# A change to a kernel

A Trainium2 kernel in raw Bass. Each change is traced through the code before it is run; then its result is given, and at the end why.

## The inputs

From the reference program:

~~~python
D_MODEL = 1024
BATCH = 1
SEQ = 256
DEPTH = 2
CHUNK = 128
A_GROUPS = 4
A_GROUP_DIM = 128
A_WIDTH = A_GROUPS * A_GROUP_DIM
B_HEADS = 4
B_HEAD_DIM = 128
B_WIDTH = B_HEADS * B_HEAD_DIM
B_ROT = B_HEAD_DIM // 4
IDX_HEADS = 4
IDX_DIM = 64
IDX_ROT = IDX_DIM // 4
TOPK_MAX = 256
Q_BLOCK = 128
C_WIDTH = 512
CONV_WIDTH = 3
N_BRANCH = 3
D_IN = 2 * A_WIDTH + 3 * B_WIDTH + IDX_HEADS * IDX_DIM + IDX_DIM + IDX_HEADS + 3 * C_WIDTH + N_BRANCH * D_MODEL
N_GROUPS = 4
EXP_PER_GROUP = 8
N_EXPERTS = N_GROUPS * EXP_PER_GROUP
TOP_K_EXP = 2
D_FF_EXPERT = 512
MOE_BLOCK = 128
ROPE_THETA = 500000.0
EPS = 1e-6
NEG = -1e30
kernel_name = "hybrid_gmlp_dsa_shortconv_hiermoe"
_drawn_inputs = setup_inputs
def setup_inputs(seed: int = 0) -> dict:
    key = jax.random.key(seed)
    ks = jax.random.split(key, 20)
    f32 = jnp.float32
    nrm = lambda k, shape, scale: jax.random.normal(k, shape, f32) * scale
    return {
        "x": nrm(ks[0], (BATCH, SEQ, D_MODEL), 1.0),
        "positions": jnp.broadcast_to(jnp.arange(SEQ, dtype=jnp.int32), (BATCH, SEQ)),
        "norm_mix_g": 1.0 + nrm(ks[1], (DEPTH, D_MODEL), 0.02),
        "norm_ffn_g": 1.0 + nrm(ks[2], (DEPTH, D_MODEL), 0.02),
        "norm_final_g": 1.0 + nrm(ks[3], (D_MODEL,), 0.02),
        "w_in": nrm(ks[4], (DEPTH, D_MODEL, D_IN), D_MODEL ** -0.5),
        "gmlp_ws": nrm(ks[5], (DEPTH, A_GROUPS, CHUNK, CHUNK), CHUNK ** -0.5),
        "gmlp_b": 1.0 + nrm(ks[6], (DEPTH, A_GROUPS, CHUNK), 0.02),
        "conv_w": nrm(ks[7], (DEPTH, CONV_WIDTH, C_WIDTH), CONV_WIDTH ** -0.5),
        "w_proj_a": nrm(ks[8], (DEPTH, A_WIDTH, D_MODEL), A_WIDTH ** -0.5),
        "w_proj_b": nrm(ks[9], (DEPTH, B_WIDTH, D_MODEL), B_WIDTH ** -0.5),
        "w_proj_c": nrm(ks[10], (DEPTH, C_WIDTH, D_MODEL), C_WIDTH ** -0.5),
        "w_out": nrm(ks[11], (DEPTH, D_MODEL, D_MODEL), D_MODEL ** -0.5),
        "router_group_w": nrm(ks[12], (DEPTH, D_MODEL, N_GROUPS), D_MODEL ** -0.5),
        "router_group_b": nrm(ks[13], (DEPTH, N_GROUPS), 0.01),
        "router_expert_w": nrm(ks[14], (DEPTH, D_MODEL, N_EXPERTS), D_MODEL ** -0.5),
        "router_expert_b": nrm(ks[15], (DEPTH, N_EXPERTS), 0.01),
        "expert_w_gate": nrm(ks[16], (DEPTH, N_EXPERTS, D_MODEL, D_FF_EXPERT), D_MODEL ** -0.5),
        "expert_w_up": nrm(ks[17], (DEPTH, N_EXPERTS, D_MODEL, D_FF_EXPERT), D_MODEL ** -0.5),
        "expert_w_down": nrm(ks[18], (DEPTH, N_EXPERTS, D_FF_EXPERT, D_MODEL), D_FF_EXPERT ** -0.5),
    }
def setup_inputs(seed=0):
    import zlib
    import numpy as np
    out = dict(_drawn_inputs(seed))
    spreads = {}
    factors = {'norm_final_g': 3.0, 'gmlp_b': 3.575, 'router_group_b': 6.879, 'router_expert_b': 5.078}
    for name, (base, spread) in spreads.items():
        noise = np.random.default_rng([zlib.crc32(name.encode()), seed]).standard_normal(out[name].shape)
        drawn = base * np.exp(spread * noise) if base else spread * noise
        out[name] = __import__('jax').numpy.asarray(drawn.astype(out[name].dtype))
    for name, factor in factors.items():
        out[name] = (out[name] * factor).astype(out[name].dtype)
    return out
~~~

## The kernel

This version passes the check below. Parts that the changes do not touch are left out, as marked.

~~~python
from contextlib import ExitStack
import numpy as np
import concourse.bass as bass
from concourse import mybir
P = 128
ALU = mybir.AluOpType
ACT = mybir.ActivationFunctionType
AX = mybir.AxisListType
F32 = mybir.dt.float32
F32R = mybir.dt.float32r
I32 = mybir.dt.int32
U32 = mybir.dt.uint32
# ... lines 13 to 21 left out
def build_trunk(nc, x_in, positions, norm_mix_g, norm_ffn_g, norm_final_g, w_in, gmlp_ws, gmlp_b, conv_w,
                w_proj_a, w_proj_b, w_proj_c, w_out, router_group_w, router_group_b,
                router_expert_w, router_expert_b, expert_w_gate, expert_w_up, expert_w_down, out):
    _, S, D = x_in.shape
    DEPTH, _, D_IN = w_in.shape
    NT = S // P
    KC = D // P
    HEADS, HD = 4, P
# ... lines 30 to 34 left out
    CONV = conv_w.shape[1]
    NG = router_group_w.shape[2]
    NE = router_expert_w.shape[2]
    EPG = NE // NG
    FF = expert_w_gate.shape[3]
    FC = FF // P
# ... lines 41 to 51 left out
    N_ROUTE = NG + NE
# ... lines 53 to 63 left out
    G_QI, G_Q, G_K, G_V, G_VA, G_U, G_CX, G_CC, G_CB = range(9)
# ... lines 65 to 69 left out
    def out_of(half):
        return "out", half
    STEPS = list(range(9))
    for half in range(2):
        STEPS += [gate_of(b, half) for b in BRANCHES] + [proj_of(b, half) for b in BRANCHES]
    STEPS += [out_of(0), out_of(1)]
    RESULT = {step: n for n, step in enumerate(STEPS)}
    N_RESULTS = len(STEPS)
# ... lines 78 to 90 left out
    RAW0, RAWS = 12, 6
# ... lines 92 to 112 left out
    with ExitStack() as ctx:
        place = {}
        def sb(name, shape, dt=F32):
            place[name] = -(-nc.sbuf_base // 32) * 32, shape
            return ctx.enter_context(nc.sbuf_tensor(name, shape, dt))
# ... lines 118 to 122 left out
        def sem(name):
            return ctx.enter_context(nc.semaphore(name))
        psA, psB, psC, psD = psum("psA"), psum("psB"), psum("psC"), psum("psD")
# ... lines 126 to 130 left out
        xn = sb("xn", [P, NT * D])
        hT = sb("hT", [P, KC, S])
# ... lines 133 to 194 left out
        gfin = hT[:, :, :].rearrange("p c s -> p (c s)")[:, 0:D]
        ident = sb("ident", [P, P])
        before = sb("before", [P, P])
        ones = sb("ones", [P, P])
        before_r = sb("before_r", [P, P], F32R)
        ones_r = sb("ones_r", [P, P], F32R)
        causal = sb("causal", [P, S])
# ... lines 202 to 209 stand in the diff
        g_ffn = sb("g_ffn", [P, KC])
        rg_all = sb("rg_all", [P, DEPTH, KC, NG])
        re_all = sb("re_all", [P, DEPTH, KC, NE])
        rgb_all = sb("rgb_all", [P, DEPTH, NG])
        reb_all = sb("reb_all", [P, DEPTH, NE])
        r_w = sb("r_w", [P, KC, N_ROUTE])
        r_b = sb("r_b", [P, N_ROUTE])
# ... lines 217 to 248 left out
        def part(n):
# ... lines 250 to 276 left out
        staged = [sem(f"staged{s}") for s in range(RAWS)]
        x_landed = sem("x_landed")
        pos_landed = sem("pos_landed")
        rows_landed = sem("rows_landed")
        router_landed = sem("router_landed")
# ... lines 282 to 290 left out
        hT_ps = sem("hT_ps")
# ... lines 292 to 297 left out
        logit_ps = sem("logit_ps")
        pT_ps = sem("pT_ps")
# ... lines 300 to 305 stand in the diff
        selT_ps = sem("selT_ps")
        hidT_ps = sem("hidT_ps")
# ... lines 308 to 310 left out
        xn_act = sem("xn_act")
        hT_act = sem("hT_act")
# ... lines 313 to 320 left out
        kT_act = sem("kT_act")
        exp_act = sem("exp_act")
# ... lines 323 to 328 stand in the diff
        silu_act = sem("silu_act")
        hidT_act = sem("hidT_act")
# ... lines 331 to 336 left out
        layer_params = sem("layer_params")
        inv_dve = sem("inv_dve")
        rstd_dve = sem("rstd_dve")
        xn_dve = sem("xn_dve")
        hT_dve = sem("hT_dve")
# ... lines 342 to 344 left out
        dve_out = sem("dve_out")
# ... lines 346 to 350 left out
        probs = sem("probs")
        v_normed = sem("v_normed")
# ... lines 353 to 358 stand in the diff
        over_known = sem("over_known")
        sel_ready = sem("sel_ready")
# ... lines 361 to 366 left out
        on_act = [n for n, step in enumerate(STEPS) if n <= G_U or is_gate(step)]
        on_dve = [n for n in range(N_RESULTS) if n not in on_act]
# ... lines 369 to 371 left out
        def wait_used(eng, l, i):
            if i in HALF_USES:
                eng.wait_ge(half_used, l * len(HALF_USES) + HALF_USES.index(i) + 1)
            else:
                eng.wait_ge(mixed, l * N_RESULTS + RESULT[USES[i][0]] + 1)
# ... lines 377 to 384 left out
        def sync_program(sp):
            with nc.allow_non_contiguous_dma(reason="256 positions"):
                sp.dma_start(pos_i[:, :], positions.rearrange("a (t p) -> p (a t)", p=P)).then_inc(pos_landed, 16)
# ... lines 388 to 394 stand in the diff
                def load(src, s, words, done_sem):
                    dst = slot(s, words)
                    if len(src.shape) == 3:
                        dst = dst.rearrange("p (c n) -> p c n", c=src.shape[1])
                    sp.dma_start(dst, src).then_inc(done_sem, 16)
                def load_mix(i):
                    if i >= RAWS:
                        wait_used(sp, l, i - RAWS)
                    elif l:
                        sp.wait_ge(pair_freed, ((l - 1) * MAIN_PAIRS + LAST - 1) * STAGES
# ... lines 405 to 416 left out
                    src = w.rearrange("l (c p) n -> l p c n", p=P)[l:l + 1, :, 4 * half:4 * half + 4, col:col + n]
                    load(src.rearrange("l p c n -> p (l c) n"), raw_slot(i), 4 * n, staged[raw_slot(i) - RAW0])
                def load_part(p, experts, s):
                    k, j = p // QB, p % QB
                    e = experts[j]
                    if k < 4:
                        w = (expert_w_gate, expert_w_up)[k % 2]
                        src = w.rearrange("l e (p c) n -> (l e) p (c n)", c=KC)[
                            bass.ds(e, 1), :, SLOT * (k // 2):SLOT * (k // 2 + 1)]
                    else:
                        src = expert_w_down.rearrange("l e (p c) n -> (l e) p (c n)", c=FC)[
                            bass.ds(e, 1), :, SLOT * (k - 4):SLOT * (k - 3)]
                    load(src.rearrange("e p n -> (e p) n"), s, SLOT, landed[s])
# ... lines 430 to 432 left out
                def load_ahead(s):
                    if l:
                        sp.wait_ge(pair_freed, done * STAGES)
# ... lines 436 to 441 stand in the diff
                        sp.dma_start(ws_raw[:, :, :], gmlp_ws.rearrange("l g t s -> l t g s")[
                            l:l + 1].rearrange("l t g s -> t (l g) s")).then_inc(ws_landed, 16)
                        sp.dma_start(bs_all[:, :], gmlp_b.rearrange("l g t -> l (g t)")[
                            l:l + 1].to_broadcast([P, WB])).then_inc(ws_landed, 16)
                    if USES[i] in ((G_CC, 0), (G_CB, 0)):
                        load_ahead((G_CC, G_CB).index(USES[i][0]))
                    if USES[i][1] == 0 and USES[i][0] in [gate_of(b, 1) for b in BRANCHES]:
                        if USES[i][0][1] == BRANCHES[0]:
                            sp.wait_ge(yaT_done, l + 1)
                            sp.wait_ge(pT_ps, l * 2 + 2)
                            sp.wait_ge(dve_out, l * len(on_dve) + 1 + on_dve.index(G_CB))
                        load_ahead(EARLY_AT + BRANCHES.index(USES[i][0][1]))
                def load_raw(i):
                    wait_used(sp, l, i)
                    load_main(raw_slot(i))
                def load_high(i):
                    wait_used(sp, l, i)
                    load_main(high_slot(i))
                load_raw(MIX_SLOTS - 6)
                sp.wait_ge(merged_done, l * 2 + 2)
# ... lines 462 to 464 left out
                sp.wait_ge(merged_ps, l * 2 + 2)
# ... lines 466 to 469 left out
                for n in range(SLOTS, MAIN_SLOTS):
                    i, p = (n - SLOTS) // PAIR_SLOTS, (n - SLOTS) % PAIR_SLOTS
                    if p % QB == 0:
                        sp.wait_ge(pair_freed, (done + i) * STAGES + p // QB + 1)
                        alone(sp)
                    load_main(n)
                sp.wait_ge(pairs_known, l + 2)
                sp.wait_ge(over_known, l + 1)
                alone(sp)
                over_next = sp.value_load(pairs_i[0:1, bass.ds(l + 1, 1)], min_val=0, max_val=(l + 1) * OVER_BLOCKS // QB)
                end = over_next + (l + 1) * MAIN_PAIRS
                with sp.If(over_next > over):
                    with sp.Fori(0, nc.s_assert_within(over_next - over, 0, OVER_BLOCKS // QB)) as i:
                        experts = [sp.value_load(over_i[0:1, bass.ds(i * QB + j, 1)], min_val=0, max_val=NE - 1)
                                   for j in range(QB)]
                        for p in range(PAIR_SLOTS):
                            if p % QB == 0:
# ... lines 487 to 508 stand in the diff
            gp.memset(ident[:, :], 0.0).then_inc(zeroed, 1)
            gp.memset(before[:, :], 0.0).then_inc(zeroed, 1)
# ... lines 511 to 528 left out
            for l in range(DEPTH):
                pool.wait_ge(wsT_act, l + 1)
                alone(pool)
                gp.affine_select(out=wsT[:, :, :], in_=wsT[:, :, :], compare_op=ALU.is_ge, fill=0.0, base=0,
# ... lines 533 to 539 stand in the diff
            def sqrt_table():
                sc.activation(spare[:, :], ones[:, 0:1], ACT.Sqrt)
            for l in range(DEPTH):
                over = over_next if l else 0
                start = over + l * MAIN_PAIRS
                def even_bank(ps, b, dst, gain):
                    for c in range(2):
                        ins = sc.activation(dst[:, 2 * b + c, :], ps[:, b % 2, c * S:(c + 1) * S], ACT.Copy,
                                            scale=gain[:, 2 * b + c:2 * b + c + 1])
                    ins.then_inc(hT_act, 1)
                def mixing_norm():
# ... lines 551 to 553 left out
                    sc.activation(xn[:, 0:D], x[:, 0, :], ACT.Square, accum_out=ss[:, 0:1]).then_inc(ss_act, 1)
                    root_of(0)
                    high(unit_slots(0)[0])
                    act.wait_ge(rstd_dve, l * 2 + 1)
                    sc.activation(xn[:, 0:D], x[:, 0, :], ACT.Copy, scale=rstd[:, 0:1]).then_inc(xn_act, 1)
# ... lines 559 to 576 stand in the diff
                                            x[:, t, :].rearrange("p (q c) -> p c q", c=KC), ACT.Copy, scale=rstd[:, t:t + 1])
                    ins.then_inc(xn_act, 1)
                def high(*uses):
                    for i in uses:
# ... lines 581 to 583 left out
                        sc.activation(high_and_low(i)[0], mix_slot(i), ACT.Copy).then_inc(high_act, 1)
# ... lines 585 to 587 left out
                def merged_part(half):
                    act.wait_ge(merged_ps, l * 2 + half + 1)
                    sc.activation(merged_high[:, 4 * half:4 * half + 4, :].rearrange("p (b c) s -> p b (c s)", b=2),
                                  (psC, psD)[half][:, :, :], ACT.Copy).then_inc(merged_act, 1)
                def result(n):
                    act.wait_ge(mixed, l * N_RESULTS + n + 1)
                    return (psA, psB)[n % 2]
                mixing_norm()
                high(*unit_slots(1))
                ps = result(G_QI)
                sc.activation(idx[:, :, 0:320], ps[:, :, 0:320], ACT.Copy)
                sc.activation(idx[:, :, 384:388], ps[:, :, 320:324], ACT.Copy).then_inc(act_out, 1)
                high(*unit_slots(2))
                sc.activation(q_tok, result(G_Q)[:, :, :], ACT.Copy).then_inc(act_out, 1)
                act.wait_ge(idxT_ps, l + 1)
                sc.activation(qiT[:, :, :], psC[:, 0, :].rearrange("p (a s) -> p a s", a=2), ACT.Copy)
                sc.activation(kiT[:, :], psC[:, 1, 0:S], ACT.Copy).then_inc(idxT_act, 1)
                high(*unit_slots(3))
                sc.activation(k_tok, result(G_K)[:, :, :], ACT.Copy).then_inc(act_out, 1)
# ... lines 607 to 616 left out
                sc.activation(v_tok, result(G_V)[:, :, :], ACT.Copy).then_inc(act_out, 1)
                high(*unit_slots(5))
                act.wait_ge(qT_ps, l + 1)
                sc.activation(qT.rearrange("p (b h) s -> p b (h s)", b=2), psD[:, :, :], ACT.Copy).then_inc(qT_act, 1)
                sc.activation(vg[:, :, :], result(G_VA)[:, :, :], ACT.Gelu_apprx_tanh).then_inc(act_out, 1)
                high(*unit_slots(6))
                act.wait_ge(kT_ps, l + 1)
                sc.activation(kT.rearrange("p (b h) s -> p b (h s)", b=2), psC[:, :, :], ACT.Copy).then_inc(kT_act, 1)
# ... lines 625 to 638 left out
                sc.activation(pT[:, 1:3, :, :].rearrange("p k h q -> p k (h q)"), psC[:, :, :], ACT.Copy).then_inc(pT_act, 1)
                high(*unit_slots(10))
                act.wait_ge(ybT_ps, l + 1)
                sc.activation(ybT[:, :, :].rearrange("p (b h) s -> p b (h s)", b=2), psD[:, :, :], ACT.Copy).then_inc(ybT_act, 1)
                act.wait_ge(wsT_ps, l + 1)
                sc.activation(wsT[:, :, :].rearrange("p h s -> p (h s)"), psC[:, 0, :], ACT.Copy).then_inc(wsT_act, 1)
                act.wait_ge(dve_out, l * len(on_dve) + 1 + on_dve.index(G_CB))
                sc.activation(branch_high[2][:, :, :], ycT[:, :, :], ACT.Copy).then_inc(branch_act, 1)
# ... lines 647 to 669 left out
                def pair(g):
# ... lines 671 to 680 left out
                    sc.activation(hidT.rearrange("p c n -> p (c n)"), psD[:, 0, :], ACT.Copy).then_inc(hidT_act, 1)
                    act.wait_ge(pair_freed, g * STAGES + STAGES)
                    for n in range(2):
                        sc.activation(y_high[:, n, :], psC[:, n, :], ACT.Copy).then_inc(y_act, 1)
# ... lines 685 to 694 left out
            sc.activation(xn[:, 0:D], x[:, 0, :], ACT.Square, accum_out=ss[:, 0:1]).then_inc(ss_act, 1)
            act.wait_ge(inv_dve, 3 * DEPTH + 1)
            sc.activation(rstd[:, :], inv[:, :], ACT.Sqrt).then_inc(root, 1)
        def vector_program(dve):
# ... lines 699 to 727 left out
            v.tensor_copy(cols[:, :], psD[:, 1, 0:cols.shape[1]]).then_inc(setup_done, 1)
# ... lines 729 to 738 left out
            for l in range(DEPTH):
# ... lines 740 to 749 left out
                        high_part, low_part = high_and_low(i)
                        v.tensor_tensor(low_part, mix_slot(i), high_part, ALU.subtract).then_inc(low_dve, 1)
# ... lines 752 to 761 stand in the diff
                    link(v.tensor_tensor_reduce(xn[:, D:2 * D], x[:, 1, :], x[:, 1, :], 1.0, 0.0, ALU.mult, ALU.add, ss[:, 1:2]))
                    dve.wait_ge(ss_act, l * 2 + which + 1)
                    variance(ss[:, :], 1.0 / D, link)
                def mixing_norm():
# ... lines 766 to 768 left out
                    v.tensor_scalar(xn[:, D:2 * D], x[:, 1, :], rstd[:, 1:2], None, ALU.mult).then_inc(xn_dve, 1)
                    parameters()
# ... lines 771 to 777 stand in the diff
                                                         g_mix[:, m:m + 1], hT_high[:, m, :], ALU.mult, ALU.subtract)
                        ins.then_inc(hT_dve, 1)
# ... lines 780 to 789 stand in the diff
                    dve.wait_ge(mixed, l * N_RESULTS + n + 1)
                    return (psA, psB)[n % 2]
                dve.wait_ge(x_landed, 16 * NT)
                mixing_norm()
                def rope(view, cos_t, sin_t, heads, half):
# ... lines 795 to 797 left out
                    cb = cos_t.unsqueeze(2).to_broadcast([P, NT, heads, half])
# ... lines 799 to 805 left out
                dve.wait_ge(act_out, l * len(on_act) + 1 + on_act.index(G_QI))
# ... lines 807 to 812 left out
                dve.wait_ge(act_out, l * len(on_act) + 1 + on_act.index(G_Q))
                rope(q_tok.rearrange("p t (h w) -> p t h w", h=HEADS), cos[:, :, :], sin[:, :, :], HEADS, ROT).then_inc(q_roped, 1)
                low(*unit_slots(3))
                dve.wait_ge(act_out, l * len(on_act) + 1 + on_act.index(G_K))
# ... lines 817 to 833 left out
                dve.wait_ge(act_out, l * len(on_act) + 1 + on_act.index(G_VA))
# ... lines 835 to 842 left out
                for b, pr, nk in ((0, p0, P), (1, rel, S)):
                    dve.wait_ge(logit_ps, l * 2 + b + 1)
                    if b == 0:
                        src = psD[:, 0, :].rearrange("p (h s) -> p h s", h=HEADS)
                        link(v.scalar_tensor_tensor(pr[:, :, 0:nk], src, LOGIT_SCALE,
                                                    maskb[:, b:b + 1, 0:nk].to_broadcast([P, HEADS, nk]), ALU.mult, ALU.add))
                    else:
                        for r in range(2):
                            src = psC[:, r, :].rearrange("p (h s) -> p h s", h=2)
# ... lines 852 to 859 left out
                v.tensor_copy(zz, result(G_CX)[:, :, :].rearrange("p b (m s) -> p b m s", m=2)).then_inc(dve_out, 1)
                dve.wait_ge(dve_out, l * len(on_dve) + 1 + on_dve.index(G_CX))
# ... lines 862 to 871 left out
                ps = result(G_CC)
                v.tensor_tensor(zz, ps[:, :, :].rearrange("p b (m s) -> p b m s", m=2), zz, ALU.mult).then_inc(dve_out, 1)
                dve.wait_ge(dve_out, l * len(on_dve) + 1 + on_dve.index(G_CC))
# ... lines 875 to 884 left out
                ps = result(G_CB)
                v.tensor_tensor(ycT[:, :, :].rearrange("p (b m) s -> p b (m s)", b=2), ps[:, :, :],
                                tmp[:, :].rearrange("p (b n) -> p b n", b=2), ALU.mult).then_inc(dve_out, 1)
# ... lines 888 to 897 left out
                dve.wait_ge(act_out, l * len(on_act) + 1 + on_act.index(G_U))
# ... lines 899 to 917 left out
                for half in range(2):
                    dst = merged[:, :, 512 * half:512 * half + 512]
                    t2 = tmp[:, :].rearrange("p (b n) -> p b n", b=2)
                    for i, branch in enumerate(BRANCHES):
                        n = RESULT[proj_of(branch, half)]
                        gate = gates[:, branch].rearrange("p (b h) s -> p b (h s)", b=2)
                        dve.wait_ge(act_out, l * len(on_act) + 1 + on_act.index(RESULT[gate_of(branch, half)]))
                        v.tensor_tensor(dst if i == 0 else t2, result(n)[:, :, :], gate, ALU.mult).then_inc(dve_out, 1)
                        dve.wait_ge(dve_out, l * len(on_dve) + 1 + on_dve.index(n))
# ... lines 927 to 940 left out
                low(*unit_slots(19))
                merged_part(1)
# ... lines 943 to 957 stand in the diff
                    ins = v.max(gtop[:, t, :], glog[:, t, :])
                link(ins, True)
# ... lines 960 to 962 left out
                v.tensor_tensor(ex[:, :, 0:NG], glog[:, :, 0:NG], gtop[:, :, 0:1].to_broadcast([P, NT, NG]), ALU.subtract)
                link(v.tensor_copy(gidx[:, :], gtop_i[:, :, 0]))
                for t in range(NT):
                    ins = v.tensor_scalar(gpen[:, t, :], iota[:, 0:NG], gidx[:, t:t + 1], NEG, ALU.not_equal, ALU.mult)
# ... lines 967 to 976 left out
                v.tensor_tensor(ex[:, :, NG:NG + 1], etop[:, :, 1:2], etop[:, :, 0:1], ALU.subtract).then_inc(route_args, 1)
# ... lines 978 to 982 left out
                v.tensor_tensor(member[:, :, :], oh0[:, :, :], oh1[:, :, :], ALU.add).then_inc(members, 1)
# ... lines 984 to 996 left out
                def choose_weights(i):
                    blk = i * QB
                    v.tensor_copy(ident_w[:, P:].rearrange("p (t h j) -> p t h j", t=NT, h=2),
                                  wt_parts[:, :, :, bass.ds(blk, QB)]).then_inc(pair_w_ready, 1)
# ... lines 1001 to 1009 left out
                def gathered(g):
                    for b in range(2):
                        dve.wait_ge(gather_ps, g * 2 + b + 1)
                        v.tensor_tensor(xT[:, 4 * b:4 * b + 4, :], psA[:, b, :].rearrange("p (c n) -> p c n", c=4),
                                              g_ffn[:, 4 * b:4 * b + 4].unsqueeze(2).to_broadcast([P, 4, P]), ALU.mult).then_inc(xT_done, 1)
                def add_rows(g, last=False):
                    for t in range(NT):
                        dve.wait_ge(scatter_ps[t], g + 1)
                        v.tensor_tensor(x[:, t, :].rearrange("p (b n) -> p b n", b=2), x[:, t, :].rearrange("p (b n) -> p b n", b=2),
                                        (psB if last and t else psA)[:, :, :], ALU.add).then_inc(x_added, 1)
# ... lines 1020 to 1023 left out
                def pair_rest(g, gather_next, beside_down=None):
                    dve.wait_ge(pair_freed, g * STAGES + 4)
                    dve.wait_ge(silu_act, g + 1)
                    v.scalar_tensor_tensor(hid, silu, slot_w, psB[:, 1, :], ALU.mult, ALU.mult).then_inc(hid_done, 1)
# ... lines 1028 to 1031 left out
                    for n in range(2):
                        dve.wait_ge(y_act, g * 2 + n + 1)
                        v.tensor_tensor(y_low[:, n, :], psC[:, n, :], y_high[:, n, :], ALU.subtract).then_inc(y_dve, 1)
                def pair_count():
# ... lines 1036 to 1043 left out
                    v.tensor_copy(pairs_i[:, bass.ds(l + 1, 1)], pairs_f[:, :]).then_inc(pairs_known, 1)
                def overflow_experts():
                    src, dst = cumA, cumB
                    for s in (1, 2, 4, 8, 16):
                        link(v.tensor_tensor(dst[:, 16:], src[:, 16:], src[:, 16 - s:16 + NE - s], ALU.add))
                        src, dst = dst, src
# ... lines 1050 to 1093 left out
            last(v.tensor_tensor_reduce(xn[:, D:2 * D], x[:, 1, :], x[:, 1, :], 1.0, 0.0, ALU.mult, ALU.add, ss[:, 1:2]))
            dve.wait_ge(ss_act, 2 * DEPTH + 1)
            variance(ss[:, :], 1.0 / D, last)
            last(newton_step(3 * DEPTH + 1, last))
            dve.wait_ge(gfin_landed, 16)
            for t in range(NT):
                v.scalar_tensor_tensor(xn[:, t * D:(t + 1) * D], x[:, t, :], rstd[:, t:t + 1], gfin[:, :],
                                       ALU.mult, ALU.mult).then_inc(final_done, 1)
# ... lines 1102 to 1108 stand in the diff
            for l in range(DEPTH):
                over = over_next if l else 0
                done = over + l * MAIN_PAIRS
# ... lines 1112 to 1115 left out
                def product(o, xs, ws, weights_stationary, start, stop):
                    for i, (a, b) in enumerate(TERMS):
# ... lines 1118 to 1120 left out
                def free_result(n):
                    if n < 2:
                        return
                    if n - 2 in on_act:
                        pe.wait_ge(act_out, l * len(on_act) + 1 + on_act.index(n - 2))
                    else:
                        pe.wait_ge(dve_out, l * len(on_dve) + 1 + on_dve.index(n - 2))
# ... lines 1128 to 1145 stand in the diff
                    n = N_IDX if step == G_QI else WB
                    ps = (psA, psB)[RESULT[step] % 2]
                    free_result(RESULT[step])
                    if token_major(step):
                        for i in range(2):
                            w = split(USE[step, i])
# ... lines 1152 to 1158 stand in the diff
                            ins.then_inc((half_used, mixed)[i], 1)
                        return
                    w = [split(USE[step, i]) for i in range(2)]
                    for m in range(4):
                        for c in range(KC):
                            ins = product(ps[:, m // 2, (m % 2) * S:(m % 2 + 1) * S], [h[:, c, :] for h in (hT_high, hT_low)],
                                          [wp[:, c % 4, m * P:(m + 1) * P] for wp in w[c // 4]], True, c == 0, c == KC - 1)
# ... lines 1166 to 1182 left out
                def head_transposes(src, ps, ready, freed, done_sem):
# ... lines 1184 to 1218 left out
                def spatial_transposes():
                    pe.wait_ge(ws_landed, l * 32 + 32)
                    for h in range(HEADS):
                        ins = te.transpose(psC[:, 0, h * P:(h + 1) * P], ws_raw[:, h, :], ident[:, :])
                    ins.then_inc(wsT_ps, 1)
                def spatial():
                    pe.wait_ge(tri_done, l + 1)
                    pe.wait_ge(v_normed, l + 1)
                    for h in range(HEADS):
                        for t in range(NT):
# ... lines 1229 to 1235 stand in the diff
                group(G_K)
                index_scores()
                group(G_V)
                head_transposes(q_tok, psD, q_roped, lambda: pe.wait_ge(rel_act, l * 2 + 1), qT_ps)
                group(G_VA)
                head_transposes(k_tok, psC, k_roped, lambda: pe.wait_ge(rel_act, l * 2 + 2), kT_ps)
# ... lines 1242 to 1261 left out
                def project(branch, half):
                    pe.wait_ge(branch_low_dve, l * 3 + BRANCHES.index(branch) + 1)
# ... lines 1264 to 1280 left out
                for part in range(2):
                    for half in range(2):
                        n = RESULT[out_of(half)]
                        w = split(USE[out_of(half), part])
                        if part == 0:
                            free_result(n)
                        if half == 0:
                            pe.wait_ge(merged_low_dve, l * 2 + part + 1)
                        for t in range(NT):
                            for c in range(4):
                                m = 4 * part + c
# ... lines 1292 to 1319 stand in the diff
                    if s in OVER_SLOTS:
                        count = count + over
                    pe.wait_ge(landed[s], count * 16)
                    return s
                def gather(b):
                    for c in range(4 * b, 4 * b + 4):
                        for t in range(NT):
                            o = t * D + c * P
# ... lines 1328 to 1348 left out
                def scatter(g, t, last=False):
                    ps = psB if last and t else psA
# ... lines 1351 to 1388 left out
                pe.wait_ge(xn_act, l * 2 + 2)
# ... lines 1390 to 1439 left out
~~~

## The check

Each version is built for the chip and then run in the instruction-level simulator with its race detector on. The run must end, and the outputs must be finite and agree with the reference within bounds. A version can fail by a data race, a semaphore race, a deadlock, NaN or inf, wrong values, a read of memory that it has not written, or a refusal by the build. The simulator fills memory that was never written with NaN and refuses most reads of bytes that still belong to an earlier tile.

## Change 1, to the kernel above

~~~diff
--- before.py
+++ after.py
@@ -202,8 +202,9 @@
         iota = sb("iota", [P, NE])
         slots1 = sb("slots1", [P, BLK])
         thresholds = sb("thresholds", [P, S // BLK - 1])
-        rows = sb("rows", [DEPTH * (KC + CONV * 4), P])
-        cols = sb("cols", [P, DEPTH * (KC + CONV * 4)])
+        FFN_COLS = DEPTH * (KC + CONV * 4)
+        rows = sb("rows", [FFN_COLS + DEPTH * KC, P])
+        cols = sb("cols", [P, FFN_COLS + DEPTH * KC])
         g_mix = sb("g_mix", [P, KC])
         w_conv = sb("w_conv", [P, CONV * 4])
         g_ffn_all = sb("g_ffn_all", [P, DEPTH, KC])
@@ -300,6 +301,8 @@
         ybT_ps = sem("ybT_ps")
         wsT_ps = sem("wsT_ps")
         vm_ps = sem("vm_ps")
+        out_ps = sem("out_ps")
+        routeT_ps = sem("routeT_ps")
         route_ps = sem("route_ps")
         rank_ps = sem("rank_ps")
         gather_ps = sem("gather_ps")
@@ -323,6 +326,7 @@
         pT_act = sem("pT_act")
         ybT_act = sem("ybT_act")
         wsT_act = sem("wsT_act")
+        routeT_act = sem("routeT_act")
         route_exp = sem("route_exp")
         trig_act = sem("trig_act")
         selT_act = sem("selT_act")
@@ -353,6 +357,8 @@
         yaT_done = sem("yaT_done")
         ycT_done = sem("ycT_done")
         merged_done = sem("merged_done")
+        x_mixed = sem("x_mixed")
+        routeT_dve = sem("routeT_dve")
         route_args = sem("route_args")
         members = sem("members")
         pairs_known = sem("pairs_known")
@@ -388,7 +394,8 @@
             for t in range(NT):
                 sp.dma_start(x[:, t, :], x_in[0, t * P:(t + 1) * P, :]).then_inc(x_landed, 16)
             sp.dma_start(rows[0:DEPTH * KC, :], norm_mix_g.rearrange("l (c p) -> (l c) p", p=P)).then_inc(rows_landed, 16)
-            sp.dma_start(rows[DEPTH * KC:, :], conv_w.rearrange("l k (c p) -> (l k c) p", p=P)).then_inc(rows_landed, 16)
+            sp.dma_start(rows[DEPTH * KC:FFN_COLS, :], conv_w.rearrange("l k (c p) -> (l k c) p", p=P)).then_inc(rows_landed, 16)
+            sp.dma_start(rows[FFN_COLS:, :], norm_ffn_g.rearrange("l (c p) -> (l c) p", p=P)).then_inc(rows_landed, 16)
             for l in range(DEPTH):
                 over = over_next if l else 0
                 done = over + l * MAIN_PAIRS
@@ -436,6 +443,8 @@
                     load_main(s)
                 for i in range(MIX_SLOTS):
                     load_mix(i)
+                    if l == 0 and i == RAWS - 1:
+                        router_loads(sp)
                     if USES[i] == (G_K, 0) and l:
                         sp.wait_ge(pair_freed, done * STAGES)
                     if USES[i] == (G_CX, 0):
@@ -487,22 +496,21 @@
                                 sp.wait_ge(pair_freed, (done + LAST + i) * STAGES + p // QB + 1)
                                 alone(sp)
                             load_part(p, [l * NE + e for e in experts], OVER_SLOTS[p])
-            sp.wait_ge(route_ps, DEPTH)
+            sp.wait_ge(route_ps, DEPTH * NT)
             sp.dma_start(gfin, norm_final_g.rearrange("(a d) -> a d", a=1).to_broadcast([P, D])).then_inc(gfin_landed, 16)
             for t in range(NT):
                 sp.wait_ge(final_done, t + 1)
                 sp.dma_start(out[0, t * P:(t + 1) * P, :], xn[:, t * D:(t + 1) * D]).then_inc(out_stored, 16)
             sp.wait_ge(out_stored, 16 * NT)
-        def router_loads(act):
+        def router_loads(sp):
             with nc.allow_non_contiguous_dma(reason="a few gains"):
-                act.dma_start(g_ffn_all[:, :, :], norm_ffn_g.rearrange("l (p c) -> p l c", c=KC)).then_inc(router_landed, 16)
-                act.dma_start(rg_all[:, :, :, :].rearrange("p l c n -> p l (c n)"),
-                              router_group_w.rearrange("l (p c) n -> p l (c n)", c=KC)).then_inc(router_landed, 16)
-                act.dma_start(re_all[:, :, :, :].rearrange("p l c n -> p l (c n)"),
-                              router_expert_w.rearrange("l (p c) n -> p l (c n)", c=KC)).then_inc(router_landed, 16)
-                act.dma_start(rgb_all[:, :, :].rearrange("p l n -> p (l n)"),
+                sp.dma_start(g_ffn_all[:, :, :], norm_ffn_g.rearrange("l (p c) -> p l c", c=KC)).then_inc(router_landed, 16)
+                for l in range(DEPTH):
+                    sp.dma_start(rg_all[:, l], router_group_w.rearrange("l (c p) n -> l p c n", p=P)[l]).then_inc(router_landed, 16)
+                    sp.dma_start(re_all[:, l], router_expert_w.rearrange("l (c p) n -> l p c n", p=P)[l]).then_inc(router_landed, 16)
+                sp.dma_start(rgb_all[:, :, :].rearrange("p l n -> p (l n)"),
                               router_group_b.rearrange("(a l) n -> a (l n)", a=1).to_broadcast([P, DEPTH * NG])).then_inc(router_landed, 16)
-                act.dma_start(reb_all[:, :, :].rearrange("p l n -> p (l n)"),
+                sp.dma_start(reb_all[:, :, :].rearrange("p l n -> p (l n)"),
                               router_expert_b.rearrange("(a l) n -> a (l n)", a=1).to_broadcast([P, DEPTH * NE])).then_inc(router_landed, 16)
         def pool_program(pool):
             gp = nc.gpsimd
@@ -533,7 +541,6 @@
                                  pattern=[[0, HEADS], [1, P]], channel_multiplier=-1).then_inc(tri_done, 1)
         def scalar_program(act):
             sc = nc.scalar
-            router_loads(act)
             act.wait_ge(setup_link, TRIG_READY)
             sc.activation(sin[:, :, :], ang[:, 0], ACT.Sin)
             sc.activation(cos[:, :, :], ang[:, 1], ACT.Sin).then_inc(trig_act, 1)
@@ -559,18 +566,24 @@
                     high(unit_slots(0)[1])
                     act.wait_ge(layer_cols, l + 1)
                     for b in range(4):
-                        act.wait_ge(hT_ps, l * 8 + b + 1)
+                        act.wait_ge(hT_ps, l * 4 + b + 1)
                         even_bank((psA, psB)[b // 2], b, hT_high, g_mix)
                 def router_norm():
+                    def turned(ps, c, n, t):
+                        return sc.activation(hT[:, c:c + n, t * P:(t + 1) * P],
+                                             ps[:, t, 0:n * P].rearrange("p (c s) -> p c s", c=n), ACT.Copy)
                     sqrt_table()
-                    act.wait_ge(dve_out, (l + 1) * len(on_dve))
+                    act.wait_ge(routeT_ps, l * 3 + 1)
+                    for t in range(NT):
+                        ins = turned(psC, 0, 4, t)
+                    ins.then_inc(routeT_act, 1)
+                    act.wait_ge(x_mixed, l * 2 + 2)
                     sc.activation(xn[:, 0:D], x[:, 0, :], ACT.Square, accum_out=ss[:, 0:1]).then_inc(ss_act, 1)
-                    act.wait_ge(layer_params, l + 1)
-                    act.wait_ge(hT_ps, l * 8 + 5)
-                    even_bank(psA, 0, hT, g_ffn)
+                    act.wait_ge(routeT_ps, l * 3 + 2)
+                    turned(psD, 4, 4, 0).then_inc(routeT_act, 1)
+                    act.wait_ge(routeT_ps, l * 3 + 3)
+                    turned(psD, 4, 2, 1).then_inc(routeT_act, 1)
                     root_of(2)
-                    act.wait_ge(hT_ps, l * 8 + 7)
-                    even_bank(psB, 2, hT, g_ffn)
                     act.wait_ge(rstd_dve, l * 2 + 2)
                     for t in range(NT):
                         ins = sc.activation(xn[:, t * D:(t + 1) * D].rearrange("p (c q) -> p c q", c=KC),
@@ -752,10 +765,11 @@
                 def parameters():
                     v.tensor_copy(g_mix[:, :], cols[:, bass.ds(l * KC, KC)]).then_inc(layer_cols, 1)
                     v.tensor_copy(w_conv[:, :], cols[:, bass.ds(l * (4 * CONV) + DEPTH * KC, 4 * CONV)])
-                    dve.wait_ge(router_landed, 16 * 5)
+                    dve.wait_ge(router_landed, 16 * (3 + 2 * DEPTH))
                     v.tensor_copy(g_ffn[:, :], g_ffn_all[:, bass.ds(l, 1), :].rearrange("p l c -> p (l c)"))
-                    v.tensor_copy(r_w[:, :, 0:NG], rg_all[:, bass.ds(l, 1), :, :].rearrange("p l c n -> p (l c) n"))
-                    v.tensor_copy(r_w[:, :, NG:], re_all[:, bass.ds(l, 1), :, :].rearrange("p l c n -> p (l c) n"))
+                    gain = cols[:, FFN_COLS + l * KC:FFN_COLS + (l + 1) * KC].unsqueeze(2)
+                    v.tensor_tensor(r_w[:, :, 0:NG], rg_all[:, l], gain.to_broadcast([P, KC, NG]), ALU.mult)
+                    v.tensor_tensor(r_w[:, :, NG:], re_all[:, l], gain.to_broadcast([P, KC, NE]), ALU.mult)
                     v.tensor_copy(r_b[:, 0:NG], rgb_all[:, bass.ds(l, 1), :].rearrange("p l n -> p (l n)"))
                     v.tensor_copy(r_b[:, NG:], reb_all[:, bass.ds(l, 1), :].rearrange("p l n -> p (l n)")).then_inc(layer_params, 1)
                 def squares(which):
@@ -771,7 +785,7 @@
                     dve.wait_ge(layer_params, l + 1)
                     low(*unit_slots(0))
                     for b in range(4):
-                        dve.wait_ge(hT_act, l * 6 + b + 1)
+                        dve.wait_ge(hT_act, l * 4 + b + 1)
                         for c in range(2):
                             m = 2 * b + c
                             ins = v.scalar_tensor_tensor(hT_low[:, m, :], (psA, psB)[b // 2][:, b % 2, c * S:(c + 1) * S],
@@ -780,10 +794,8 @@
                     low(*unit_slots(1))
                 def router_norm():
                     squares(1)
-                    for b, ps in ((1, psA), (3, psB)):
-                        dve.wait_ge(hT_ps, l * 8 + 5 + b)
-                        v.tensor_tensor(hT[:, 2 * b:2 * b + 2, :], ps[:, 1, :].rearrange("p (c s) -> p c s", c=2),
-                                        g_ffn[:, 2 * b:2 * b + 2].unsqueeze(2).to_broadcast([P, 2, S]), ALU.mult).then_inc(hT_dve, 1)
+                    dve.wait_ge(routeT_ps, l * 3 + 3)
+                    v.tensor_copy(hT[:, 6:8, P:S], psD[:, 1, 2 * P:4 * P].rearrange("p (c s) -> p c s", c=2)).then_inc(routeT_dve, 1)
                     newton_step(l * 3 + 3, link).then_inc(rstd_dve, 1)
                     dve.wait_ge(rstd_dve, l * 2 + 2)
                 def result(n):
@@ -943,15 +955,16 @@
                 for half in range(2):
                     n = RESULT[out_of(half)]
                     dst = x[:, :, 512 * half:512 * half + 512]
-                    v.tensor_tensor(dst, dst, result(n)[:, :, :], ALU.add).then_inc(dve_out, 1)
+                    dve.wait_ge(out_ps, l * 2 + half + 1)
+                    v.tensor_tensor(dst[:, 0, :], dst[:, 0, :], (psA, psB)[n % 2][:, 0, :], ALU.add).then_inc(x_mixed, 1)
+                    v.tensor_tensor(dst[:, 1, :], dst[:, 1, :], result(n)[:, 1, :], ALU.add).then_inc(dve_out, 1)
                 dve.wait_ge(dve_out, (l + 1) * len(on_dve))
                 router_norm()
-                dve.wait_ge(route_ps, l + 1)
-                lg = psC[:, :, 0:N_ROUTE]
+                lg = psB[:, :, 0:N_ROUTE]
                 for t in range(NT):
+                    dve.wait_ge(route_ps, l * 2 + t + 1)
                     v.scalar_tensor_tensor(elog[:, t].rearrange("p g e -> p (g e)"), lg[:, t, NG:], rstd[:, t:t + 1],
                                            r_b[:, NG:], ALU.mult, ALU.add)
-                for t in range(NT):
                     ins = v.scalar_tensor_tensor(glog[:, t, 0:NG], lg[:, t, 0:NG], rstd[:, t:t + 1], r_b[:, 0:NG], ALU.mult, ALU.add)
                 link(ins, True)
                 for t in range(NT):
@@ -1102,7 +1115,7 @@
         def tensor_program(pe):
             te = nc.tensor
             pe.wait_ge(consts, 3)
-            pe.wait_ge(rows_landed, 32)
+            pe.wait_ge(rows_landed, 48)
             n_rows = rows.shape[0]
             te.transpose(psD[:, 1, 0:n_rows], rows[:, :], ident[0:n_rows, 0:n_rows]).then_inc(cols_ps, 1)
             pe.wait_ge(setup_done, 1)
@@ -1128,18 +1141,26 @@
                 def spin(n):
                     for _ in range(n):
                         te.matmul(psD[:, 1, 0:P], ones[:, :], before[:, :], start=True, stop=True)
-                def norm_transposes(which):
-                    if which == 0:
-                        pe.wait_ge(xn_act, l * 2 + 1)
-                        pe.wait_ge(xn_dve, l + 1)
-                    else:
-                        pe.wait_ge(dve_out, (l + 1) * len(on_dve))
+                def route_transposes(ps, half, ts):
+                    for t in ts:
+                        for c in range(4):
+                            o = (4 * half + c) * P
+                            ins = te.transpose(ps[:, t, c * P:(c + 1) * P], x[:, t, o:o + P], ident[:, :])
+                    ins.then_inc(routeT_ps, 1)
+                def route(half, t):
+                    for c in range(4 * half, 4 * half + 4):
+                        ins = te.matmul(psB[:, t, 0:N_ROUTE], hT[:, c, t * P:(t + 1) * P], r_w[:, c, :],
+                                        start=c == 0, stop=c == KC - 1)
+                    return ins
+                def norm_transposes():
+                    pe.wait_ge(xn_act, l * 2 + 1)
+                    pe.wait_ge(xn_dve, l + 1)
                     for b in range(4):
                         ps = (psA, psB)[b // 2]
                         for c in range(2):
                             m = 2 * b + c
                             for t in range(NT):
-                                src = xn[:, t * D + m * P:t * D + (m + 1) * P] if which == 0 else x[:, t, m::KC]
+                                src = xn[:, t * D + m * P:t * D + (m + 1) * P]
                                 ins = te.transpose(ps[:, b % 2, c * S + t * P:c * S + t * P + P], src, ident[:, :])
                         ins.then_inc(hT_ps, 1)
                 def group(step):
@@ -1152,7 +1173,7 @@
                             for c in range(4):
                                 k = 4 * i + c
                                 if step == G_QI and k in (0, 4, 6):
-                                    pe.wait_ge(hT_dve, l * 6 + max(k // 2, 1) + 1)
+                                    pe.wait_ge(hT_dve, l * 4 + max(k // 2, 1) + 1)
                                 for t in range(NT):
                                     ins = product(ps[:, t, 0:n], [h[:, k, t * P:(t + 1) * P] for h in (hT_high, hT_low)],
                                                   [wp[:, c, :] for wp in w], False, k == 0, k == KC - 1)
@@ -1229,7 +1250,7 @@
                             o = psC[:, h // 2, (h % 2) * S + t * P:(h % 2) * S + (t + 1) * P]
                             ins = te.matmul(o, vg[:, t, h * HD:(h + 1) * HD], wsT[:, h, :], start=True, stop=True)
                     ins.then_inc(vm_ps, 1)
-                norm_transposes(0)
+                norm_transposes()
                 group(G_QI)
                 group(G_Q)
                 index_transposes()
@@ -1292,28 +1313,37 @@
                                 o = slice(t * P, (t + 1) * P)
                                 ins = product((psA, psB)[n % 2][:, t, :], [merged_high[:, m, o], merged_low[part][:, c, o]],
                                               [wp[:, c, :] for wp in w], False, m == 0, m == KC - 1)
+                            if part == 1 and t == 0:
+                                ins.then_inc(out_ps, 1)
+                                if half == 1:
+                                    pe.wait_ge(dve_out, l * len(on_dve) + 1 + on_dve.index(RESULT[out_of(0)]))
+                                    route_transposes(psC, 0, range(NT))
                         if part == 0:
                             ins.then_inc(half_used, 1)
                         if part == 0 and half == 0:
                             merged_transposes(1)
                         if part == 1:
                             ins.then_inc(mixed, 1)
-                norm_transposes(1)
-                for c in range(KC):
-                    if c % 4 == 0:
-                        pe.wait_ge(hT_act, l * 6 + 4 + c // 4 + 1)
-                    if c % 4 == 2:
-                        pe.wait_ge(hT_dve, l * 6 + 4 + c // 4 + 1)
-                    for t in range(NT):
-                        ins = te.matmul(psC[:, t, 0:N_ROUTE], hT[:, c, t * P:(t + 1) * P], r_w[:, c, :],
-                                        start=c == 0, stop=c == KC - 1)
-                ins.then_inc(route_ps, 1)
-                spin(14)
+                pe.wait_ge(x_mixed, l * 2 + 2)
+                route_transposes(psD, 1, (0,))
+                pe.wait_ge(layer_params, l + 1)
+                pe.wait_ge(routeT_act, l * 3 + 1)
+                for t in range(NT):
+                    route(0, t)
+                pe.wait_ge(dve_out, (l + 1) * len(on_dve))
+                route_transposes(psD, 1, (1,))
+                pe.wait_ge(routeT_act, l * 3 + 2)
+                route(1, 0).then_inc(route_ps, 1)
+                pe.wait_ge(routeT_act, l * 3 + 3)
+                pe.wait_ge(routeT_dve, l + 1)
+                route(1, 1).then_inc(route_ps, 1)
+                spin(15)
                 pe.wait_ge(members, l + 1)
                 for o, w, t, start, stop in ((0, before_r, 0, True, True), (1, ones_r, 0, True, False), (1, before_r, 1, False, True),
                                              (2, ones_r, 0, True, False), (2, ones_r, 1, False, True)):
                     ins = te.matmul(psD[:, 0, o * NE:(o + 1) * NE], w[:, :], member[:, t, :], start=start, stop=stop)
                 ins.then_inc(rank_ps, 1)
+                spin(4)
                 def expert_arrived(i, p, tail):
                     s = OVER_SLOTS[p] if tail else pair_slot(i, p)
                     count = l * LOADS[s] + (LOADS[s] + i if tail else (i * PAIR_SLOTS + p) // SLOTS + 1)
~~~

### Trace

1. The hunks, in order.
- `rows`/`cols` grow from 40 to 56 (`FFN_COLS` = 2·(8+12) = 40, plus 16).
- Five new semaphores: `out_ps`, `routeT_ps`, `routeT_act`, `x_mixed`, `routeT_dve`.
- SP: a third `rows` DMA; `router_loads` moves from ACT to SP at `l == 0, i == 5`; the `gfin` wait becomes `route_ps >= 4`.
- `router_loads`: 7 DMAs on `router_landed`; `rg_all`/`re_all` in `(c p)` layout.
- ACT: `hT_ps` stride 4; `router_norm` copies psC and psD into `hT`.
- DVE: `router_landed` wait 112; `r_w` multiplied by the gain; `hT_act` stride 4; a copy of `psD[:, 1, 256:512]` into `hT[:, 6:8, P:S]`; the residual add split by `t`; logits read from psB.
- PE: `rows_landed` 48; `route_transposes`, `route`; `hT_dve` stride 4; `out_ps`; new router order; `spin(15)`, `spin(4)`.

2. Counts. `rows_landed`: three DMAs give 48, the wait is 48. `router_landed`: 1 + 2·2 + 2 = 7 DMAs give 112, and 16·(3+4) = 112. `hT_ps`, `hT_act`, `hT_dve` each lose their router increments and keep 4 a layer. `routeT_ps` and `routeT_act` rise 3 a layer, `out_ps`, `x_mixed` and `route_ps` 2, `routeT_dve` 1. For l = 1 the waits are `routeT_ps` 4, 5, 6, `x_mixed` 4, `route_ps` 3, 4. All are reachable. `x_mixed` has one producer, DVE, whose queue is strict FIFO, so 2 means both adds. Waits on these counters in lines left out cannot be checked.

3. Can the late `router_loads` deadlock? SP reaches it after `load_mix(5)`. At l = 0, `load_mix(i)` waits only for `i >= RAWS` = 6, and the printed `G_K` wait needs `l`. The seven DMAs are issued before any wait on compute, so DVE's `router_landed` wait in `parameters` is met.

4. Layout and operands. `rows[40:56]` row l·8+c holds `norm_ffn_g[l, c·128+p]`; the transpose writes `psD[:, 1, 0:56]`, and the setup copy uses `cols.shape[1]`, so `cols[:, 40:56]` is written before `parameters`. `rg_all[:, l]` holds row c·128+p at [p, c]. `route_transposes` reads `x[:, t, (4·half+c)·128 ...]`, the same feature order. `g_ffn` keeps `(p c)` for the expert path, unchanged. Both `tensor_tensor` inputs are SBUF from partition 0. `turned` writes `[P, n, 128]` from `[P, n, 128]`. Shapes and orders agree.

5. The residual add. For half 0: `out_ps >= 1` follows the last matmul into bank t = 0; DVE reads `ps[:, 0, :]` while PE writes `ps[:, 1, :]`, a different bank. The Trainium skill, "TensorE: Matmul & The Clock Gate", states that matmuls complete in program order, so the increment on the last one covers the group. `result(n)` waits `mixed` before the t = 1 read. `route_transposes(psC, 0, ...)` reads `x[:, 0:2, 0:512]` after `dve_out` for `out_of(0)`, which sits on the t = 1 add, behind the t = 0 add on DVE. `route_transposes(psD, 1, (0,))` waits `x_mixed >= 2`; the `(1,)` call waits the last `dve_out`. Earlier readers of psC and psD are covered by `merged_low_dve` at `part` 1; the body of DVE's `merged_part` is left out.

6. `route(0, t)` writes `psB[:, t, 0:36]`. `STEPS` has 9 + 12 + 2 = 23 entries, so `out_of(0)` is n = 21, psB, and `out_of(1)` is n = 22, psA. Is psB free? PE has waited `dve_out` for result 21 before the psC transposes, so both DVE reads of psB are done. Each t has its own bank, so the two open accumulation groups do not clear each other's bits. DVE reads `lg[:, 0]` after `route_ps >= 1` while PE writes bank 1. This suspicion closes on that `dve_out` wait.

7. ACT's `Square` reads `x[:, 0, :]` after `x_mixed >= 2` and writes `xn[:, 0:D]`; DVE's `squares(1)` uses `xn[:, D:2D]`. The two halves are disjoint and `ss_act` orders the use of `ss`.

8. The copies out of `psD[:, 1]` at l = 0. PE fills `psD[:, 1, 0:512]`, one 2 KiB bank, and raises `routeT_ps` to 3. ACT runs `act.wait_ge(routeT_ps, l * 3 + 3)` then `turned(psD, 4, 2, 1)`, a read of `psD[:, 1, 0:256]` on all 128 partitions. DVE runs `dve.wait_ge(routeT_ps, l * 3 + 3)` then `v.tensor_copy(hT[:, 6:8, P:S], psD[:, 1, 2 * P:4 * P] ...)`, a read of columns 256:512 of the same bank, same partitions. Does anything order the two? DVE before its copy waits `dve_out`, `ss_act` (in `squares`) and `routeT_ps`. `ss_act` is raised by the `Square`, two instructions before ACT's bank-1 read, so it does not cover it. `variance` is left out, but it precedes `root_of(2)` on the other engine and `routeT_act` is waited on only by PE. ACT before its read waits only `routeT_ps`; `routeT_dve` is waited on only by PE; `root_of(2)` comes after the read. The Trainium skill, "PSUM — Partial Sum Buffer", states that two engines on one bank and quadrant collide, a ScalarE read with a VectorE read included, even at disjoint columns. The removed code split psA and psB by bank: ACT bank 0, DVE bank 1. The new split is inside one bank, and both readers are released by the same increment: an unordered bank conflict in every layer.

9. The `hT` destinations of those copies are disjoint: chunks 4:6 and 6:8 at columns 128:256. `route(1, 1)` waits both `routeT_act >= 3` and `routeT_dve >= 1`, so `spin(15)`, which writes `psD[:, 1, 0:128]`, comes after both reads. The rank matmuls write `psD[:, 0]` after `routeT_act >= 2` released it.

10. `spin(4)` writes `psD[:, 1, 0:128]` after `rank_ps` while the ranks in `psD[:, 0]` are read, another bank. Whether a later user of `psD[:, 1]` meets it is in lines left out. The `gfin` DMA into `hT` waits `route_ps >= 4`, after the last PE read of `hT`, which follows the ACT and DVE writes.

11. Weighing. Counts, layouts and shapes hold, and no deadlock or build refusal shows in the printed lines. One fault stands: step 8, ACT and DVE reading `psD` bank 1 with no order between them, first met in layer 0's router and independent of schedule, since no semaphore links the two. The Trainium skill does not say how the race detector treats two reads, which leaves some room for a pass. The forecast is a PSUM bank conflict.

Verdict before the run: it fails with a data race (chance of passing: 24 in 100).

### Result

The version failed with a data race.

~~~text
PsumBankConflict: PSUM bank conflict (core 0): Activation READ(psD) and the earlier DVE READ(psD) both use PSUM bank 7, partitions 0-31, and nothing orders them: the earlier instruction is DVE instruction #212 and engine Activation is only synchronized with DVE instructions through #207.
Prior Instruction I-2998 : DVE TensorCopy wait:S[routeT_ps]>=3 out=[dt.float32@hT_set+1664:[[2048, 128], [256, 2], [1, 128]]] in=[dt.float32@psD_set+768:[[1024, 128], [1, 256]]]  update:S[routeT_dve]++1
Current Instruction I-1776 : ACT Activation wait:S[routeT_ps]>=3 out=[dt.float32@hT_set+1152:[[2048, 128], [256, 2], [1, 128]]] in=[dt.float32@psD_set+512:[[1024, 128], [1, 256]], 0, 1, 0] func=ActivationFunctionType.Copy  update:S[routeT_act]++1
~~~

## Trying a fix

Step 8 found it. In the message I-2998 is DVE's copy at psD+768, I-1776 is ACT's read at psD+512, both released by routeT_ps>=3 on bank 7. ACT knows DVE only through #207, not #212. A repair must order the pair; making DVE wait for routeT_act keeps the split.

~~~diff
--- before.py
+++ after.py
@@ -796,4 +796,5 @@
                     squares(1)
                     dve.wait_ge(routeT_ps, l * 3 + 3)
+                    dve.wait_ge(routeT_act, l * 3 + 3)
                     v.tensor_copy(hT[:, 6:8, P:S], psD[:, 1, 2 * P:4 * P].rearrange("p (c s) -> p c s", c=2)).then_inc(routeT_dve, 1)
                     newton_step(l * 3 + 3, link).then_inc(rstd_dve, 1)
~~~

ACT's third routeT_act increment of a layer sits on its bank 7 read, so DVE's copy now follows it. ACT makes that read before root_of(2) and needs only earlier DVE work, so no cycle appears. The next increment comes from ACT itself, after the counted ones, so the count is safe. The main risk is a hidden second fault: hT and xn are written earlier than before, and likely sharers of their bytes are in left-out lines. Chance of passing: 70 in 100.

The patched version passed the check.

The run confirms that DVE's wait on `routeT_act` orders the two copies and that no second fault shows in the check; the patched version was not run on a chip. The patch cures the fault and gives up the overlap of ACT's and DVE's copies. The try says "A repair must order the pair", but separate banks would also do. The older `routeT_ps` wait beside it is now redundant. The forecast's worry over `hT` and `xn` was a guess at left-out lines.

## Why change 1 failed

The Trainium skill, "PSUM — Partial Sum Buffer", gives the deciding rule: two engines on one bank and quadrant collide, two readers included, even at disjoint columns. The original kernel kept its router copies apart by bank, ACT on bank 0 of each tensor and DVE on `ps[:, 1, :]`. Change 1 gave ACT and DVE different columns of `psD[:, 1]`, one bank, and released both reads by the same `routeT_ps` increment.

A run on a chip could go wrong if the two reads overlap in time: by that page, overlapping reads raise a collision error and mostly return wrong data (this kernel not run on a chip).

The trace in hindsight. The forecast was right, and step 8 decided it. Step 8 says that ACT waits only for `routeT_ps` before its read; it also waits for `x_mixed`, but DVE raises that before its copy, so the conclusion stands. The result settles the doubt of step 11: the detector reports two unordered reads of one bank. Steps 2, 5, 8 and 10 leaned on left-out lines (other waits on the counters, `merged_part`, `variance`, later users of `psD[:, 1]`); for step 8 the message shows that no hidden wait covers the DVE copy, and the patched version, which differs by one wait in DVE's `router_norm`, passed.

To carry over. When a change splits the evacuation of a PSUM result between ScalarE and VectorE, work out the 2 KiB bank and the quadrants that each engine reads. Reads of different columns of one bank and quadrant, released by the same semaphore, are still a conflict unless something orders one read after the other.
